# A change to a kernel

A Trainium2 kernel in Tile for eight cores. Each change is traced through the code before it is run; then its result is given, and at the end why.

## The inputs

From the reference program:

~~~python
D_MODEL = 1024
BATCH = 1
SEQ = 1024
DEPTH = 1
CHUNK = 64
Q_BLOCK = 128
HEAD_DIM = 64
FOX_HEADS = 8
SB_HEADS = 8
FOX_WIDTH = FOX_HEADS * HEAD_DIM
SB_WIDTH = SB_HEADS * HEAD_DIM
MIX_WIDTH = FOX_WIDTH + SB_WIDTH
IN_SPLITS = (FOX_WIDTH, FOX_WIDTH, FOX_WIDTH, FOX_WIDTH, FOX_HEADS,
             SB_WIDTH, SB_WIDTH, SB_WIDTH, SB_WIDTH)
IN_WIDTH = 4 * FOX_WIDTH + FOX_HEADS + 4 * SB_WIDTH
DEEPNORM_ALPHA = (2.0 * DEPTH) ** 0.25
DEEPNORM_BETA = (8.0 * DEPTH) ** -0.25
LN_EPS = 1e-5
kernel_name = "hybrid_fox_stickbreaking_deepnorm_adaln"
_drawn_inputs = setup_float32
def setup_float32(seed: int = 0) -> dict:
    key = jax.random.key(0)
    ks = jax.random.split(key, 16)
    x = jax.random.normal(ks[0], (BATCH, SEQ, D_MODEL), jnp.float32)
    c = jax.random.normal(ks[1], (BATCH, D_MODEL), jnp.float32)
    w_ada = jax.random.normal(ks[2], (DEPTH, D_MODEL, 3 * D_MODEL), jnp.float32) * (0.5 * D_MODEL ** -0.5)
    b_ada = 0.02 * jax.random.normal(ks[3], (DEPTH, 3 * D_MODEL), jnp.float32)
    col_scale = []
    for idx, w in enumerate(IN_SPLITS):
        is_value = idx in (2, 6)
        col_scale.append(jnp.full((w,), DEEPNORM_BETA if is_value else 1.0, jnp.float32))
    col_scale = jnp.concatenate(col_scale)
    w_in = jax.random.normal(ks[4], (DEPTH, D_MODEL, IN_WIDTH), jnp.float32) * (D_MODEL ** -0.5) * col_scale
    b_f = 2.0 + 0.5 * jax.random.normal(ks[5], (DEPTH, FOX_HEADS), jnp.float32)
    w_out = jax.random.normal(ks[6], (DEPTH, MIX_WIDTH, D_MODEL), jnp.float32) * (MIX_WIDTH ** -0.5) * DEEPNORM_BETA
    ln_g = 1.0 + 0.02 * jax.random.normal(ks[7], (DEPTH, D_MODEL), jnp.float32)
    ln_b = 0.02 * jax.random.normal(ks[8], (DEPTH, D_MODEL), jnp.float32)
    return {"x": x, "c": c, "w_ada": w_ada, "b_ada": b_ada, "w_in": w_in, "b_f": b_f,
            "w_out": w_out, "ln_g": ln_g, "ln_b": ln_b}
def setup_float32(seed=0):
    import zlib
    import numpy as np
    out = dict(_drawn_inputs(seed))
    spreads = {}
    factors = {'b_ada': 8.0, 'b_f': 64.0, 'ln_g': 8.19, 'ln_b': 8.56}
    for name, (base, spread) in spreads.items():
        noise = np.random.default_rng([zlib.crc32(name.encode()), seed]).standard_normal(out[name].shape)
        drawn = base * np.exp(spread * noise) if base else spread * noise
        out[name] = __import__('jax').numpy.asarray(drawn.astype(out[name].dtype))
    for name, factor in factors.items():
        out[name] = (out[name] * factor).astype(out[name].dtype)
    return out
def setup_inputs():
    return {k: jnp.asarray(v).astype(jnp.bfloat16) for k, v in setup_float32(0).items()}
~~~

## The kernel

This version passes the check below. Lines that stand in the diff are not repeated here, as marked.

~~~python
import contextlib
from concourse import mybir
import concourse.bass as bass
from concourse import dve_ops
from concourse.masks import make_identity
F32 = mybir.dt.float32
BF = mybir.dt.bfloat16
AF = mybir.ActivationFunctionType
ALU = mybir.AluOpType
ALPHA = 2.0 ** 0.25
EPS = 1e-5
NEG = -1e30
GROUPS = [list(range(8))]
PIECES = [(0, 512), (512, 768), (768, 1024)]
def input_shard_spec():
    cores = ("core_a", "core_b", "hbm")
    return {"c": (None, cores), "w_ada": (None, cores, None)}
def kernel(tc, ins, outs):
    nc = tc.nc
    ET = mybir.EngineType
# ... lines 21 to 27 stand in the diff
        _body(tc, nc, ins, outs[0], pid, sb, pa, pb, pc, es)
def _body(tc, nc, ins, out, pid, sb, pa, pb, pc, es):
    x, c, w_ada, b_ada = ins["x"], ins["c"], ins["w_ada"], ins["b_ada"]
    w_in, b_f, w_out = ins["w_in"], ins["b_f"], ins["w_out"]
    ln_g, ln_b = ins["ln_g"], ins["ln_b"]
    V, A, G, PE, SP = nc.vector, nc.scalar, nc.gpsimd, nc.tensor, nc.sync
# ... lines 34 to 40 stand in the diff
        return pc.tile([128, 512], dt, name=name, tag="C")
    def after(ins_, on):
        tc.add_manual_dep(ins_.ins, on.ins.name,
                          mybir.DependencyInfo(mybir.DependencyClass.Sync, mybir.DependencyReason.DATA), reason="queue order")
    def mm(out_, lhsT, rhs, start, stop=True, skip=False, **kw):
        return PE.matmul(out_, lhsT=lhsT, rhs=rhs, start=start, stop=stop, skip_group_check=skip, **kw)
    ccol = T([128, 1], BF, "ccol")
    A.dma_start(out=ccol[:], in_=c[0:1, :].rearrange("o p -> p o"))
    bada = T([24, 128], BF, "bada")
    A.dma_start(out=bada[:], in_=b_ada[0].rearrange("(t p) -> t p", p=128))
    xm = T([128, 1024], BF, "xm")
    for i in range(2):
        SP.dma_start(out=xm[:, i * 512:(i + 1) * 512], in_=x[0, bass.ds(pid * 128, 128), i * 512:(i + 1) * 512])
    wa = T([128, 3072], BF, "wa")
    SP.dma_start(out=wa[:, 0:2048], in_=w_ada[0, :, 0:2048])
    W = T([128, 8, 513], BF, "W")
    goff = {0: (0, 2056), 1: (512, 2568), 2: (1536, 3592), 3: (1024, 3080)}
    def loadw(g):
        return [SP.dma_start(
            out=W[:, :, g * 128 + s * 64: g * 128 + (s + 1) * 64],
            in_=w_in[0, :, bass.ds(pid * 64 + goff[g][s], 64)].rearrange("(t p) c -> p t c", p=128)) for s in range(2)]
# ... lines 62 to 98 stand in the diff
    tpc = PC("tpc", BF)
    PE.transpose(tpc[:, 0:24], bada[:], idb[0:24, 0:24])
# ... lines 101 to 144 stand in the diff
    SP.dma_start(out=bfc[:], in_=b_f[0:1, bass.ds(pid, 1)].to_broadcast([128, 1]))
    SP.dma_start(out=wa[:, 2048:3072], in_=w_ada[0, :, 2048:3072])
    loadw(2)
    wo = T([128, 8, 1024], BF, "wo")
# ... lines 149 to 245 stand in the diff
    for b in range(3):
# ... lines 247 to 304 stand in the diff
    def gmm(h, ts):
        if ts[0] == 0:
            gp[h] = PC(f"gp{h}")
# ... lines 308 to 327 stand in the diff
            if zdiag:
                mm(zp[:, 0:128], idh[a][64:128, :], mh2[a][64:128, :], False, skip=True)
        Lt = T([128, n2], BF, f"L_{h}_{j}")
        L[(h, j)] = Lt
        A.activation(Lt[:], zp[:, 0:n2], AF.Softplus)
        s0 = -3.0e38 if kc == 0 else mcol[:, i, 0:1]
        V.custom_op(dve_ops.TENSOR_TENSOR_REDUCE_ADD_MAX, out=junk[kc][:, 0:n1], in0=sp[:, 0:n1], in1=nfb[:, kc * 512:kc * 512 + n1],
# ... lines 335 to 467 stand in the diff
        V.bn_aggr(mv2[:], st2[:])
# ... lines 469 to 478 stand in the diff
        V.tensor_scalar(ve[:], va[:], -1.0, EPS / (ALPHA * ALPHA), op0=ALU.mult, op1=ALU.add)
        rs2 = T([128, 1], F32, f"rs2{i}")
        G.tensor_tensor(rs2[:], ve[:], mh[:], op=ALU.pow)
        t1 = T([128, cw], F32, f"t1{i}")
# ... lines 483 to 522 stand in the diff
~~~

## The check

Each version is built for the chip and then run in the instruction-level simulator with its race detector on. The run must end, and the outputs must be finite and agree with the reference within bounds. A version can fail by a data race, a semaphore race, a deadlock, NaN or inf, wrong values, a read of memory that it has not written, or a refusal by the build. The simulator fills memory that was never written with NaN and refuses most reads of bytes that still belong to an earlier tile. Tile gives a tile its slot at its first write; tiles of one tag take their slots in the order in which the code first writes them, while other ready work may be reordered; a deadlock over slots is found when the kernel is built.

## Change 1, to the kernel above

~~~diff
--- before.py
+++ after.py
@@ -21,7 +21,7 @@
     pid = nc.sync.partition_id()
     with contextlib.ExitStack() as es:
         sb = es.enter_context(tc.sbuf_pool(name="sb", bufs=1))
-        pa = es.enter_context(tc.psum_pool(name="pa", bufs=4))
+        pa = es.enter_context(tc.psum_pool(name="pa", bufs=2))
         pb = es.enter_context(tc.psum_pool(name="pb", bufs=3))
         pc = es.enter_context(tc.psum_pool(name="pc", bufs=1))
         es.enter_context(tc.manual_schedule(engines={ET.PE, ET.Activation, ET.DVE, ET.SP, ET.Pool}))
@@ -34,7 +34,7 @@
     def T(shape, dt, name):
         return sb.tile(shape, dt, name=name)
     def PA(name, dt=F32):
-        return pa.tile([128, 512], dt, name=name, tag="A")
+        return pa.tile([128, 2, 512], dt, name=name, tag="A")
     def PB(name, dt=F32):
         return pb.tile([128, 512], dt, name=name, tag="B")
     def PC(name, dt=F32):
@@ -62,37 +62,33 @@
     loadw(3)
     SP.dma_start(out=W[:, :, 512:513], in_=w_in[0, :, bass.ds(pid + 2048, 1)].rearrange("(t p) c -> p t c", p=128))
     loadw(0)
+    pieces = []
+    for i, (a0, a1) in enumerate(PIECES):
+        R = (a1 - a0) // 8
+        nt = 128 // R
+        pieces.append(dict(i=i, a0=a0, a1=a1, w=a1 - a0, h=a0 // 512, nj=a1 // 128, R=R, nt=nt, cw=1024 // nt,
+                           Y=T([128, a1 - a0], BF, f"Y{i}"), ya=T([128, 8, R], BF, f"ya{i}"),
+                           gat=T([128, 8, 1024 // nt], BF, f"gat{i}")))
+    allcol = T([128, 8, 16], F32, "allcol")
+    allgate = T([128, 8, 8], F32, "allgate")
+    uT = [T([128, 8, 4, 128], BF, f"uT{h}") for h in range(2)]
+    bufs = [allcol, uT[0], uT[1], allgate] + [p["ya"] for p in pieces] + [p["gat"] for p in pieces]
     idb = T([128, 128], BF, "idb")
     G.memset(idb[:], 0.0)
     G.affine_select(idb[:], idb[:], pattern=[[-1, 128]], compare_op=ALU.not_equal, fill=1.0, base=0, channel_multiplier=1)
     mh = T([128, 1], F32, "mh")
     G.memset(mh[:], -0.5)
-    allcol = T([128, 8, 16], F32, "allcol")
-    allgate = T([128, 8, 8], F32, "allgate")
-    uT = [T([128, 8, 4, 128], BF, f"uT{h}") for h in range(2)]
-    cc = es.enter_context(contextlib.ExitStack())
-    cx = cc.enter_context(tc.collective(replica_groups=GROUPS, shared_outs=[allcol[:], uT[0][:], uT[1][:], allgate[:]], sems=4))
-    qf = T([128, 1024], BF, "qf")
-    kf = T([128, 1024], BF, "kf")
-    qs = T([128, 1024], BF, "qs")
-    ks = T([128, 1024], BF, "ks")
-    vf = T([128, 8, 64], BF, "vf")
-    vs = T([128, 8, 64], BF, "vs")
-    ML = T([128, 8, 128], BF, "ML")
+    cx = es.enter_context(tc.collective(replica_groups=GROUPS, shared_outs=[b_[:] for b_ in bufs], sems=len(bufs)))
+    def exchange(k, src, **pat):
+        n_ = cx.remote_dma_broadcast_einops(bufs[k][:] if k not in (1, 2) else bufs[k][:].rearrange("p r t s -> p r (t s)"),
+                                            src, remote_sem=cx.sems[k], **pat)
+        return lambda: cx.wait_inc(cx.sems[k], n_, acquire=[bufs[k][:]])
     wrm = T([128, 512], BF, "wrm")
     V.memset(wrm[:], 0.0)
-    V.memset(ML[:], 0.0)
-    V.memset(qf[64:128, :], 0.0)
-    V.memset(kf[64:128, :], 0.0)
-    V.memset(kf[96:98, :], 1.0)
-    V.memset(qs[0:64, :], 0.0)
-    V.memset(ks[0:64, :], 0.0)
-    ones64 = T([128, 64], BF, "ones64")
-    V.memset(ones64[:], 1.0)
-    ones1 = T([1, 128], BF, "ones1")
-    V.memset(ones1[:], 1.0)
-    selS = T([128, 8, 32], BF, "selS")
-    V.memset(selS[:], 1.0)
+    def warm(n, name):
+        d_ = PC(name)
+        for _ in range(n):
+            mm(d_[:], wrm[:, 0:128], wrm[:], True)
     th = T([128, 1], F32, "th")
     cs = T([128, 1], BF, "cs")
     A.activation(th[:], ccol[:], AF.Tanh, scale=0.5)
@@ -101,44 +97,41 @@
     V.scalar_tensor_tensor(cs[:], th[:], 1.0, ccol[:], op0=ALU.add, op1=ALU.mult)
     bT = T([128, 24], F32, "bT")
     V.tensor_copy(bT[:], tpc[:, 0:24])
-    def warm(n):
-        dump = PC(f"dump{n}")
-        for _ in range(n):
-            mm(dump[:], wrm[:, 0:128], wrm[:], True)
-    warm(2)
-    def rstd_of(var_ap, eps, name):
-        ve = T([128, 1], F32, name + "e")
-        rs = T([128, 1], F32, name + "r")
-        V.tensor_scalar(ve[:], var_ap, eps, None, op0=ALU.add)
-        G.tensor_tensor(rs[:], ve[:], mh[:], op=ALU.pow)
-        return rs
+    ones64 = T([128, 64], BF, "ones64")
+    G.memset(ones64[:], 1.0)
+    ones1 = T([1, 128], BF, "ones1")
+    G.memset(ones1[:], 1.0)
+    selS = T([128, 8, 32], BF, "selS")
+    G.memset(selS[:], 1.0)
     G.affine_select(selS[:], selS[:], pattern=[[1, 8], [-1, 32]], compare_op=ALU.is_gt, fill=0.0, base=0, channel_multiplier=0)
     st = T([128, 2, 6], F32, "st")
     mv = T([128, 2], F32, "mv")
     for i in range(2):
         V.bn_stats(st[:, i, :], xm[:, i * 512:(i + 1) * 512])
     V.bn_aggr(mv[:], st[:].rearrange("p a b -> p (a b)"))
-    rs1 = rstd_of(mv[:, 1:2], EPS, "rs1")
+    ve1 = T([128, 1], F32, "ve1")
+    rs1 = T([128, 1], F32, "rs1")
+    V.tensor_scalar(ve1[:], mv[:, 1:2], EPS, None, op0=ALU.add)
+    G.tensor_tensor(rs1[:], ve1[:], mh[:], op=ALU.pow)
+    pm = PC("pm")
+    for j in range(16):
+        mm(pm[:, j:j + 1], wa[:, j * 128:(j + 1) * 128], cs[:], True)
     nmr = T([128, 1], F32, "nmr")
     xn = T([128, 1024], BF, "xn")
     xnT = [T([128, 512], BF, f"xnT{h}") for h in range(2)]
     V.scalar_tensor_tensor(nmr[:], mv[:, 0:1], -1.0, rs1[:], op0=ALU.mult, op1=ALU.mult)
     A.activation(xn[:, 512:1024], xm[:, 512:1024], AF.Identity, bias=nmr[:, 0:1], scale=rs1[:, 0:1])
     V.tensor_scalar(xn[:, 0:512], xm[:, 0:512], mv[:, 0:1], rs1[:, 0:1], op0=ALU.subtract, op1=ALU.mult)
-    pm = PC("pm")
+    col = T([128, 24], F32, "col")
+    V.tensor_scalar(col[:, 0:16], pm[:, 0:16], 0.5, None, op0=ALU.mult)
+    rcv_col = exchange(0, col[:, 0:16], repeat="R p f -> S p R f")
+    rcv_u = []
     for h in range(2):
         tp = PB(f"tp{h}", BF)
         for t in range(4):
             PE.transpose(tp[:, t * 128:(t + 1) * 128], xn[:, (h * 4 + t) * 128:(h * 4 + t + 1) * 128], idb[:])
-        if h == 0:
-            for j in range(16):
-                mm(pm[:, j:j + 1], wa[:, j * 128:(j + 1) * 128], cs[:], True)
         last_ev = V.tensor_copy(xnT[h][:], tp[:])
-    col = T([128, 24], F32, "col")
-    V.tensor_scalar(col[:, 0:16], pm[:, 0:16], 0.5, None, op0=ALU.mult)
-    inc1 = cx.remote_dma_broadcast_einops(uT[0][:].rearrange("p r t s -> p r (t s)"), xnT[0][:], remote_sem=cx.sems[1], repeat="R p f -> S p R f")
-    inc = cx.remote_dma_broadcast_einops(allcol[:], col[:, 0:16], remote_sem=cx.sems[0], repeat="R p f -> S p R f")
-    inc2 = cx.remote_dma_broadcast_einops(uT[1][:].rearrange("p r t s -> p r (t s)"), xnT[1][:], remote_sem=cx.sems[2], repeat="R p f -> S p R f")
+        rcv_u.append(exchange(1 + h, xnT[h][:], repeat="R p f -> S p R f"))
     for ins_ in loadw(1):
         after(ins_, last_ev)
     bfc = T([128, 1], BF, "bfc")
@@ -149,97 +142,106 @@
     wv = w_out[0].rearrange("(s r d) c -> s d r c", s=2, d=64)
     for s in range(2):
         SP.dma_start(out=wo[s * 64:(s + 1) * 64, :, :], in_=wv[s])
-    xr, lng, lnb = [], {}, {}
-    for i, (q0, q1) in enumerate(PIECES):
-        R = (q1 - q0) // 8
-        nt = 128 // R
-        cw = 1024 // nt
-        t_ = T([128, cw], BF, f"xr{i}")
+    lng, lnb = {}, {}
+    for p in pieces:
+        i, R, nt, cw = p["i"], p["R"], p["nt"], p["cw"]
+        p["xr"] = T([128, cw], BF, f"xr{i}")
         for e in range(nt):
-            SP.dma_start(out=t_[e * R:(e + 1) * R, :], in_=x[0, bass.ds(pid * R + q0, R), e * cw:(e + 1) * cw])
-        xr.append(t_)
+            SP.dma_start(out=p["xr"][e * R:(e + 1) * R, :], in_=x[0, bass.ds(pid * R + p["a0"], R), e * cw:(e + 1) * cw])
         if R not in lng:
             lng[R] = T([128, cw], BF, f"lng{R}")
             lnb[R] = T([128, cw], BF, f"lnb{R}")
             for e in range(nt):
                 SP.dma_start(out=lng[R][e * R:(e + 1) * R, :], in_=ln_g[0:1, e * cw:(e + 1) * cw].to_broadcast([R, cw]))
                 SP.dma_start(out=lnb[R][e * R:(e + 1) * R, :], in_=ln_b[0:1, e * cw:(e + 1) * cw].to_broadcast([R, cw]))
-    G.affine_select(ks[0:32, :].rearrange("p (b k) -> p b k", b=8), ks[0:32, :].rearrange("p (b k) -> p b k", b=8),
-                    pattern=[[-1, 8], [0, 128]], compare_op=ALU.not_equal, fill=-1.0, base=0, channel_multiplier=1)
-    ctri = T([128, 128], F32, "ctri")
-    G.memset(ctri[:], 1.0)
-    G.affine_select(ctri[:], ctri[:], pattern=[[1, 128]], compare_op=ALU.is_ge, fill=0.0, base=0, channel_multiplier=-1)
-    onesf = T([128, 128], F32, "onesf")
-    G.memset(onesf[:], 1.0)
-    idh = [T([128, 128], BF, f"idh{a}") for a in range(2)]
-    mh2 = [T([128, 128], BF, f"mh2{a}") for a in range(2)]
-    for a in range(2):
-        G.memset(idh[a][:], 0.0)
-        G.memset(mh2[a][:], 0.0)
-        for s in range(2):
-            r = slice(s * 64, s * 64 + 64)
-            G.affine_select(idh[a][r, :], idh[a][r, :], pattern=[[-1, 128]], compare_op=ALU.not_equal, fill=1.0, base=a * 64, channel_multiplier=1)
-        G.affine_select(mh2[a][0:64, :], mh2[a][0:64, :], pattern=[[-1, 128]], compare_op=ALU.is_ge, fill=NEG, base=a * 64, channel_multiplier=1)
-        G.affine_select(mh2[a][64:128, :], mh2[a][64:128, :], pattern=[[1, 128]], compare_op=ALU.is_gt, fill=NEG, base=-a * 64, channel_multiplier=-1)
-    idn = T([128, 128], BF, "idn")
-    G.memset(idn[:], 0.0)
-    G.affine_select(idn[:], idn[:], pattern=[[-1, 128]], compare_op=ALU.not_equal, fill=-1.0, base=0, channel_multiplier=1)
-    mF = T([128, 128], BF, "mF")
-    mS = T([128, 128], BF, "mS")
-    G.memset(mF[:], 0.0)
-    G.memset(mS[:], 0.0)
-    G.affine_select(mF[:], mF[:], pattern=[[1, 128]], compare_op=ALU.is_ge, fill=NEG, base=0, channel_multiplier=-1)
-    G.affine_select(mS[:], mS[:], pattern=[[1, 128]], compare_op=ALU.is_gt, fill=NEG, base=0, channel_multiplier=-1)
-    ntri = T([128, 128], BF, "ntri")
-    G.memset(ntri[:], -1.0)
-    G.affine_select(ntri[:], ntri[:], pattern=[[-1, 128]], compare_op=ALU.is_ge, fill=0.0, base=0, channel_multiplier=1)
-    pairM = {}
-    for R in lng:
-        nt = 128 // R
-        pairM[R] = T([128, 128], F32, f"pairM{R}")
-        G.memset(pairM[R][:], 0.0)
-        for k in range(-(nt - 1), nt):
-            G.affine_select(pairM[R][:], pairM[R][:], pattern=[[-1, 128]], compare_op=ALU.not_equal, fill=1.0 / nt, base=k * R, channel_multiplier=1)
-    cx.wait_inc(cx.sems[0], inc, acquire=[allcol[:]])
-    cx.wait_inc(cx.sems[1], inc1, acquire=[uT[0][:]])
-    cx.wait_inc(cx.sems[2], inc2, acquire=[uT[1][:]])
+    rcv_col()
+    for r_ in rcv_u:
+        r_()
     msum = T([128, 16], F32, "msum")
     V.tensor_reduce(msum[:], allcol[:].rearrange("p r j -> p j r"), axis=mybir.AxisListType.X, op=ALU.add)
+    sc1 = T([128, 8], F32, "sc1")
+    V.scalar_tensor_tensor(sc1[:], msum[:, 8:16], 1.0, bT[:, 8:16], op0=ALU.add, op1=ALU.add)
     shT = T([128, 8], BF, "shT")
     V.tensor_tensor(shT[:], msum[:, 0:8], bT[:, 0:8], op=ALU.add)
-    sc1 = T([128, 8], F32, "sc1")
-    V.scalar_tensor_tensor(sc1[:], msum[:, 8:16], 1.0, bT[:, 8:16], op0=ALU.add, op1=ALU.add)
     Wm = T([128, 8, 513], BF, "Wm")
-    def scalew(lo, hi):
+    def scalew(eng, lo, hi):
         for t in range(8):
-            V.tensor_scalar(Wm[:, t, lo:hi], W[:, t, lo:hi], sc1[:, t:t + 1], None, op0=ALU.mult)
+            eng.tensor_scalar(Wm[:, t, lo:hi], W[:, t, lo:hi], sc1[:, t:t + 1], None, op0=ALU.mult)
     bias = T([128, 3], F32, "bias")
     def biasof(gk):
         bp = PC(f"bp{gk}")
         for t in range(8):
             mm(bp[:, 0:1], W[:, t, gk * 128:(gk + 1) * 128], shT[:, t:t + 1], t == 0, t == 7)
         V.tensor_copy(bias[:, gk:gk + 1], bp[:, 0:1])
-    warm(8)
+    warm(2, "warm0")
     vbp = PC("vbp")
     for t in range(8):
         mm(vbp[0:1, 0:129], shT[:, t:t + 1], W[:, t, 384:513], t == 0, t == 7)
+    scalew(V, 384, 513)
+    scalew(G, 0, 128)
     vb = T([1, 3, 129], BF, "vb")
-    for i in range(3):
-        V.tensor_copy(vb[:, i, :], vbp[0:1, 0:129])
-    scalew(384, 513)
-    scalew(0, 128)
+    V.tensor_copy(vb[:], vbp[0:1, 0:129].rearrange("p (o c) -> p o c", o=1).to_broadcast([1, 3, 129]))
     biasof(0)
     qs8 = T([128, 1], F32, "qs8")
     V.tensor_scalar(qs8[:], bias[:, 0:1], 0.125, None, op0=ALU.mult)
+    warm(6, "warm1")
+    qa = T([128, 1024], BF, "qa")
+    ka = T([128, 1024], BF, "ka")
+    qf = T([128, 1024], BF, "qf")
+    kf = T([128, 1024], BF, "kf")
+    qs = T([128, 1024], BF, "qs")
+    ks = T([128, 1024], BF, "ks")
+    vf = T([128, 8, 64], BF, "vf")
+    vs = T([128, 8, 64], BF, "vs")
+    ML = T([128, 8, 128], BF, "ML")
+    NL = T([128, 8, 128], BF, "NL")
+    for t_ in (ks[0:64, :], ML[:], NL[:], qf[64:128, :], kf[64:128, :], qs[0:64, :]):
+        V.memset(t_, 0.0)
+    V.memset(kf[96:98, :], 1.0)
+    V.memset(qf[96:101, :], 1.0)
+    ctri = T([128, 128], F32, "ctri")
+    onesf = T([128, 128], F32, "onesf")
+    idf = T([128, 128], F32, "idf")
+    idn = T([128, 128], BF, "idn")
+    idh = [T([128, 128], BF, f"idh{a}") for a in range(2)]
+    mh2 = [T([128, 128], BF, f"mh2{a}") for a in range(2)]
+    mF = T([128, 128], BF, "mF")
+    mS = T([128, 128], BF, "mS")
+    ntri = T([128, 128], BF, "ntri")
+    pairM = {R: T([128, 128], F32, f"pairM{R}") for R in lng}
+    for t_, v_ in [(ctri, 1.0), (onesf, 1.0), (idf, 0.0), (idn, 0.0), (idh[0], 0.0), (idh[1], 0.0), (mh2[0], 0.0), (mh2[1], 0.0),
+                   (mF, 0.0), (mS, 0.0), (ntri, -1.0)] + [(m_, 0.0) for m_ in pairM.values()]:
+        V.memset(t_[:], v_)
+    ks8 = ks[0:32, :].rearrange("p (b k) -> p b k", b=8)
+    G.affine_select(ks8, ks8, pattern=[[-1, 8], [0, 128]], compare_op=ALU.not_equal, fill=-1.0, base=0, channel_multiplier=1)
+    G.affine_select(ctri[:], ctri[:], pattern=[[1, 128]], compare_op=ALU.is_ge, fill=0.0, base=0, channel_multiplier=-1)
+    G.affine_select(idn[:], idn[:], pattern=[[-1, 128]], compare_op=ALU.not_equal, fill=-1.0, base=0, channel_multiplier=1)
+    for a in range(2):
+        for s in range(2):
+            r = slice(s * 64, s * 64 + 64)
+            G.affine_select(idh[a][r, :], idh[a][r, :], pattern=[[-1, 128]], compare_op=ALU.not_equal, fill=1.0, base=a * 64, channel_multiplier=1)
+        G.affine_select(mh2[a][0:64, :], mh2[a][0:64, :], pattern=[[-1, 128]], compare_op=ALU.is_ge, fill=NEG, base=a * 64, channel_multiplier=1)
+        G.affine_select(mh2[a][64:128, :], mh2[a][64:128, :], pattern=[[1, 128]], compare_op=ALU.is_gt, fill=NEG, base=-a * 64, channel_multiplier=-1)
     vp = [PB(f"vp{b}") for b in range(3)]
-    for b in range(3):
-        n = 3 if b < 2 else 2
-        mm(vp[b][:, 0:n * 129], ones1[:], vb[:, 0:n, :].rearrange("p a b -> p (a b)"), True)
-    for half in range(2):
+    def vmm(half):
         for sti in range(8):
             b, i = divmod(sti, 3)
             for t in range(4 * half, 4 * half + 4):
                 mm(vp[b][:, i * 129:(i + 1) * 129], uT[half][:, sti, t % 4, :], Wm[:, t, 384:513], False, skip=True)
+    QK = [PA(f"qk{gk}") for gk in range(2)]
+    def qk(gk, ts):
+        for t in ts:
+            for h in range(2):
+                mm(QK[gk][:, h, :], Wm[:, t, gk * 128:(gk + 1) * 128], uT[t // 4][:, 4 * h:4 * h + 4, t % 4, :], t == 0, t == 7)
+    for b in range(3):
+        n = 3 if b < 2 else 2
+        mm(vp[b][:, 0:n * 129], ones1[:], vb[:, 0:n, :].rearrange("p a b -> p (a b)"), True)
+    vmm(0)
+    qk(0, range(0, 4))
+    vmm(1)
+    qk(0, range(4, 8))
+    scalew(G, 128, 256)
+    biasof(1)
     negb = T([128, 1], F32, "negb")
     V.tensor_scalar(negb[:], bfc[:], -1.0, None, op0=ALU.mult)
     nlf = T([128, 8], F32, "nlf")
@@ -247,58 +249,66 @@
         n = 3 if b < 2 else 2
         v3 = vp[b][:, 0:n * 129].rearrange("p (a b) -> p a b", b=129)
         A.activation(nlf[:, b * 3:b * 3 + n], v3[:, :, 128], AF.Softplus, bias=negb[:], scale=-1.0)
+    for b in range(3):
+        n = 3 if b < 2 else 2
+        v3 = vp[b][:, 0:n * 129].rearrange("p (a b) -> p a b", b=129)
         V.tensor_copy(vf[:, b * 3:b * 3 + n, :], v3[:, :, 0:64])
-        V.tensor_copy(vs[:, b * 3:b * 3 + n, :], v3[:, :, 64:128])
-    QK = [[PA(f"qk{gk}{h}") for h in range(2)] for gk in range(2)]
-    def qk(gk):
-        for t in range(8):
-            for h in range(2):
-                mm(QK[gk][h][:], Wm[:, t, gk * 128:(gk + 1) * 128], uT[t // 4][:, 4 * h:4 * h + 4, t % 4, :], t == 0, t == 7)
-    qk(0)
-    for h in range(2):
-        hs = slice(h * 512, (h + 1) * 512)
-        V.tensor_scalar(qf[0:64, hs], QK[0][h][0:64, :], bias[0:64, 0:1], 0.125, op0=ALU.add, op1=ALU.mult)
-        A.activation(qs[64:128, hs], QK[0][h][64:128, :], AF.Identity, bias=qs8[64:128, 0:1], scale=0.125)
-    scalew(128, 256)
-    biasof(1)
+        A.copy(vs[:, b * 3:b * 3 + n, :], v3[:, :, 64:128])
     nlx = T([128, 8], F32, "nlx")
     zer = T([128, 8], F32, "zer")
     V.memset(zer[:], 0.0)
     V.memset(nlx[:, 0:1], 0.0)
     V.tensor_tensor_scan(nlx[:, 1:8], nlf[:, 0:7], zer[:, 0:7], 0.0, op0=ALU.add, op1=ALU.add)
-    qk(1)
+    V.tensor_scalar(qa[:, 0:512], QK[0][:, 0, :], bias[:, 0:1], 0.125, op0=ALU.add, op1=ALU.mult)
+    A.activation(qa[:, 512:1024], QK[0][:, 1, :], AF.Identity, bias=qs8[:, 0:1], scale=0.125)
+    qk(1, range(0, 4))
     nfp = PC("nfp")
     mm(nfp[:, 0:8], ctri[:], nlf[:], True, False)
     mm(nfp[:, 0:8], onesf[:], nlx[:], False, True)
     nf = T([128, 8], F32, "nf")
+    r1 = T([128, 8], F32, "nr1")
+    r2 = T([128, 8], F32, "nr2")
+    nhl = T([128, 2, 8], BF, "nhl")
     V.tensor_copy(nf[:], nfp[:, 0:8])
-    nhi = T([128, 8], BF, "nhi")
-    nlo = T([128, 8], BF, "nlo")
-    V.tensor_copy(nhi[:], nf[:])
-    V.tensor_tensor(nlo[:], nf[:], nhi[:], op=ALU.subtract)
-    for h in range(2):
-        hs = slice(h * 512, (h + 1) * 512)
-        V.tensor_scalar(kf[0:64, hs], QK[1][h][0:64, :], bias[0:64, 1:2], None, op0=ALU.add)
-        A.activation(ks[64:128, hs], QK[1][h][64:128, :], AF.Identity, bias=bias[64:128, 1:2])
-    pg = PC("pg")
-    for j in range(8):
-        mm(pg[:, j:j + 1], wa[:, (16 + j) * 128:(17 + j) * 128], cs[:], True)
-    V.tensor_scalar(col[:, 16:24], pg[:, 0:8], 0.5, None, op0=ALU.mult)
-    inc3 = cx.remote_dma_broadcast_einops(allgate[:], col[:, 16:24], remote_sem=cx.sems[3], repeat="R p f -> S p R f")
-    cx.wait_inc(cx.sems[3], inc3, acquire=[allgate[:]])
-    cc.close()
+    V.tensor_copy(nhl[:, 0, :], nf[:])
+    V.tensor_tensor(r1[:], nf[:], nhl[:, 0, :], op=ALU.subtract)
+    V.tensor_copy(nhl[:, 1, :], r1[:])
+    V.tensor_tensor(r2[:], r1[:], nhl[:, 1, :], op=ALU.subtract)
+    G.tensor_copy(NL[:, :, 98], nhl[:, 0, :])
+    G.tensor_copy(NL[:, :, 99], nhl[:, 1, :])
+    G.tensor_copy(NL[:, :, 100], r2[:])
+    qk(1, range(4, 8))
     nfb = T([128, 1024], F32, "nfb")
     for h in range(2):
         nbp = PB(f"nbp{h}")
         for b in range(4):
             bl = h * 4 + b
-            mm(nbp[:, b * 128:(b + 1) * 128], nhi[:, bl:bl + 1].to_broadcast([128, 128]), idb[:], True, False)
-            mm(nbp[:, b * 128:(b + 1) * 128], nlo[:, bl:bl + 1].to_broadcast([128, 128]), idb[:], False, True)
+            for z in range(2):
+                mm(nbp[:, b * 128:(b + 1) * 128], nhl[:, z, bl:bl + 1].to_broadcast([128, 128]), idb[:], z == 0, z == 1)
         A.copy(nfb[:, h * 512:(h + 1) * 512], nbp[:])
-    scalew(256, 384)
+    V.tensor_scalar(ka[:, 0:512], QK[1][:, 0, :], bias[:, 1:2], None, op0=ALU.add)
+    A.activation(ka[:, 512:1024], QK[1][:, 1, :], AF.Identity, bias=bias[:, 1:2])
+    scalew(G, 256, 384)
     biasof(2)
     gb2 = T([128, 1], F32, "gb2")
     V.tensor_scalar(gb2[:], bias[:, 2:3], 0.5, None, op0=ALU.mult)
+    G.tensor_copy(qf[0:64, :], qa[0:64, :])
+    G.tensor_copy(qs[64:128, :], qa[64:128, :])
+    G.tensor_copy(kf[0:64, :], ka[0:64, :])
+    G.tensor_copy(ks[64:128, :], ka[64:128, :])
+    pg = PC("pg")
+    for j in range(8):
+        mm(pg[:, j:j + 1], wa[:, (16 + j) * 128:(17 + j) * 128], cs[:], True)
+    V.tensor_scalar(col[:, 16:24], pg[:, 0:8], 0.5, None, op0=ALU.mult)
+    exchange(3, col[:, 16:24], repeat="R p f -> S p R f")()
+    G.affine_select(mF[:], mF[:], pattern=[[1, 128]], compare_op=ALU.is_ge, fill=NEG, base=0, channel_multiplier=-1)
+    G.affine_select(mS[:], mS[:], pattern=[[1, 128]], compare_op=ALU.is_gt, fill=NEG, base=0, channel_multiplier=-1)
+    G.affine_select(ntri[:], ntri[:], pattern=[[-1, 128]], compare_op=ALU.is_ge, fill=0.0, base=0, channel_multiplier=1)
+    G.affine_select(idf[:], idf[:], pattern=[[-1, 128]], compare_op=ALU.not_equal, fill=1.0, base=0, channel_multiplier=1)
+    for R, m_ in pairM.items():
+        nt = 128 // R
+        for k in range(-(nt - 1), nt):
+            G.affine_select(m_[:], m_[:], pattern=[[-1, 128]], compare_op=ALU.not_equal, fill=1.0 / nt, base=k * R, channel_multiplier=1)
     gb = [T([128, 512], F32, f"gb{h}") for h in range(2)]
     gs = [T([128, 512], F32, f"gs{h}") for h in range(2)]
     gp = {}
@@ -308,20 +318,23 @@
         for t in ts:
             mm(gp[h][:], Wm[:, t, 256:384], uT[t // 4][:, 4 * h:4 * h + 4, t % 4, :], t == 0, t == 7)
         if ts[-1] == 7:
-            V.tensor_scalar(gb[h][:], gp[h][:], bias[:, 2:3], None, op0=ALU.add)
+            A.activation(gb[h][:], gp[h][:], AF.Identity, bias=bias[:, 2:3])
     L = {}
     mcol = T([128, 8, 2], F32, "mcol")
     junk = [T([128, 512], BF, f"junk{i}") for i in range(2)]
+    zhold = []
     def first(i, kc, h, j):
         n1 = min(512, (i + 1) * 128 - kc * 512)
         q0, q1 = max(j * 128, h * 512), (h + 1) * 512
         n2 = q1 - q0
         sp = PB(f"s1_{i}_{kc}")
-        zp = PA(f"z1_{h}_{j}")
+        if len(zhold) == 0:
+            zhold.extend([PA(f"z1_{h}_{j}")] * 2)
+        zp = zhold.pop()[:, len(zhold), :]
         sdiag = kc * 512 + n1 == (i + 1) * 128
         zdiag = q0 == j * 128
-        mm(sp[:, 0:n1], qf[0:64, i * 128:(i + 1) * 128], kf[0:64, kc * 512:kc * 512 + n1], True)
-        mm(zp[:, 0:n2], ks[64:128, j * 128:(j + 1) * 128], qs[64:128, q0:q1], True)
+        mm(sp[:, 0:n1], qa[0:64, i * 128:(i + 1) * 128], ka[0:64, kc * 512:kc * 512 + n1], True)
+        mm(zp[:, 0:n2], ka[64:128, j * 128:(j + 1) * 128], qa[64:128, q0:q1], True)
         for a in range(2):
             if sdiag:
                 mm(sp[:, n1 - 128:n1], idh[a][0:64, :], mh2[a][0:64, :], False, skip=True)
@@ -335,133 +348,128 @@
                     s0=s0, s1=1.0, accum_out=mcol[:, i, kc:kc + 1])
     def msplit(h):
         m = mcol[:, 4 * h:4 * h + 4, h]
-        r1 = T([128, 4], F32, f"r1_{h}")
+        r1_ = T([128, 4], F32, f"r1_{h}")
         mlv = ML[:, 4 * h:4 * h + 4, :]
         V.tensor_copy(mlv[:, :, 96], m)
-        V.tensor_tensor(r1[:], m, mlv[:, :, 96], op=ALU.subtract)
-        V.tensor_copy(mlv[:, :, 97], r1[:])
+        V.tensor_tensor(r1_[:], m, mlv[:, :, 96], op=ALU.subtract)
+        V.tensor_copy(mlv[:, :, 97], r1_[:])
     def mrow(h):
         mp = PC(f"mp{h}")
         for b in range(4):
             mm(mp[:, b * 128:(b + 1) * 128], ML[:, 4 * h + b, :], idn[:], True)
-        V.tensor_copy(qf[96:98, h * 512:(h + 1) * 512], mp[96:98, :])
+        A.copy(qf[96:98, h * 512:(h + 1) * 512], mp[96:98, :])
+    def nrow(h):
+        np_ = PC(f"nr{h}")
+        for b in range(4):
+            mm(np_[:, b * 128:(b + 1) * 128], NL[:, 4 * h + b, :], idb[:], True)
+        A.copy(kf[96:101, h * 512:(h + 1) * 512], np_[96:101, :])
+        G.memset(kf[96:98, h * 512:(h + 1) * 512], 1.0)
     def suffix(h):
         sp = PC(f"suf{h}")
         js = list(range(0 if h == 0 else 1, 4 * h + 4))
         started = set()
         for j in js:
             lo = max(j * 128 - h * 512, 0)
-            for qd in range(lo // 128, 4):
-                mm(sp[qd * 32:(qd + 1) * 32, 0:128], selS[:, j, :], L[(h, j)][:, qd * 128 - lo:qd * 128 - lo + 128],
-                   qd not in started, skip=True, tile_position=(0, qd * 32))
-                started.add(qd)
-        for qd in range(4):
-            V.tensor_copy(qs[0:8, h * 512 + qd * 128:h * 512 + (qd + 1) * 128], sp[qd * 32:qd * 32 + 8, 0:128])
+            for e in range(2):
+                l2 = max(lo, e * 256)
+                if l2 < (e + 1) * 256:
+                    mm(sp[e * 64:e * 64 + 32, l2 - e * 256:256], selS[:, j, :], L[(h, j)][:, l2 - lo:(e + 1) * 256 - lo],
+                       e not in started, skip=True, tile_position=(0, e * 64))
+                    started.add(e)
+        for e in range(2):
+            A.copy(qs[0:8, h * 512 + e * 256:h * 512 + (e + 1) * 256], sp[e * 64:e * 64 + 8, 0:256])
     p0 = [(0, 0, 0, 3), (1, 0, 0, 2), (2, 0, 0, 1), (3, 0, 0, 0)]
     p1 = [(4, 0, 1, 0), (4, 1, 1, 7), (5, 0, 1, 1), (5, 1, 1, 6), (6, 0, 1, 2), (6, 1, 1, 5), (7, 0, 1, 3), (7, 1, 1, 4)]
-    gmm(0, range(0, 4))
+    gmm(0, range(0, 8))
     for p in p0[:2]:
         first(*p)
-    gmm(0, range(4, 8))
+    nrow(0)
     for p in p0[2:]:
         first(*p)
     msplit(0)
     gmm(1, range(0, 4))
-    for p in p1[:3]:
+    for p in p1[:2]:
         first(*p)
     gmm(1, range(4, 8))
-    for p in p1[3:6]:
+    for p in p1[2:4]:
+        first(*p)
+    suffix(0)
+    for p in p1[4:6]:
         first(*p)
     mrow(0)
     for p in p1[6:]:
         first(*p)
+    nrow(1)
     msplit(1)
-    suffix(0)
     gsum = T([128, 8], F32, "gsum")
+    gT = T([128, 8], BF, "gT")
+    gall = T([128, 1024], BF, "gall")
+    wg = [T([128, 1024], BF, f"wg{r}") for r in range(8)]
     V.tensor_reduce(gsum[:], allgate[:].rearrange("p r j -> p j r"), axis=mybir.AxisListType.X, op=ALU.add)
     V.tensor_tensor(gsum[:], gsum[:], bT[:, 16:24], op=ALU.add)
-    gT = T([128, 8], BF, "gT")
     V.tensor_scalar(gT[:], gsum[:], 0.5 / ALPHA, None, op0=ALU.mult)
-    gall = T([128, 1024], BF, "gall")
-    wg = [T([128, 1024], BF, f"wg{r}") for r in range(8)]
     def gateall():
         for h in range(2):
             gtp = PB(f"gtp{h}")
             for r in range(4):
                 mm(gtp[:, r * 128:(r + 1) * 128], gT[:, 4 * h + r:4 * h + r + 1].to_broadcast([128, 128]), idb[:], True)
             V.tensor_copy(gall[:, h * 512:(h + 1) * 512], gtp[:])
-        for r in range(5):
+        for r in range(4):
             G.tensor_tensor(wg[r][:], wo[:, r, :], gall[:], op=ALU.mult)
-    pieces = []
-    for i, (a0, a1) in enumerate(PIECES):
-        pieces.append(dict(i=i, a0=a0, a1=a1, w=a1 - a0, h=a0 // 512, nj=a1 // 128, R=(a1 - a0) // 8,
-                           Y=T([128, a1 - a0], BF, f"Y{i}")))
-    def scores(pc_, j):
-        i, h = pc_["i"], pc_["h"]
-        q0, q1 = max(j * 128, pc_["a0"]), pc_["a1"]
+    def wgv():
+        for r in range(4, 8):
+            V.tensor_tensor(wg[r][:], wo[:, r, :], gall[:], op=ALU.mult)
+    def scores(p, j):
+        i, h = p["i"], p["h"]
+        q0, q1 = max(j * 128, p["a0"]), p["a1"]
         n = q1 - q0
         diag = q0 == j * 128
         if j == 0:
-            pc_["ofs"] = PB(f"ofs{i}")
-            pc_["rs"] = PB(f"rs{i}")
-        sp = PA(f"s2_{i}_{j}")
-        mm(sp[:, 0:n], kf[:, j * 128:(j + 1) * 128], qf[:, q0:q1], True)
+            p["ofs"] = PB(f"ofs{i}")
+            p["shared"] = p["w"] <= 256
+            p["rs"] = p["ofs"][:, 256:512] if p["shared"] else PB(f"rs{i}")[:, :]
+        sp = PA(f"se_{i}_{j}")
+        lo = q0 - max(j * 128, h * 512)
+        mm(sp[:, 0, 0:n], kf[:, j * 128:(j + 1) * 128], qf[:, q0:q1], True)
+        mm(sp[:, 1, 0:n], ks[:, j * 128:(j + 1) * 128], qs[:, q0:q1], True)
         if diag:
-            mm(sp[:, 0:128], idb[:], mF[:], False, skip=True)
-        P = T([128, n], BF, f"P_{i}_{j}")
-        A.activation(P[:], sp[:, 0:n], AF.Exp, bias=nf[:, j:j + 1])
-        ep = PA(f"e_{i}_{j}")
-        lo = q0 - max(j * 128, h * 512)
-        mm(ep[:, 0:n], ks[:, j * 128:(j + 1) * 128], qs[:, q0:q1], True)
-        mm(ep[:, 0:n], ntri[:], L[(h, j)][:, lo:lo + n], False, skip=True)
-        if diag:
-            mm(ep[:, 0:128], idb[:], mS[:], False, skip=True)
-        w = T([128, n], BF, f"w_{i}_{j}")
-        A.activation(w[:], ep[:, 0:n], AF.Exp)
-        pc_[j] = (P, w)
-    def pv(pc_, j):
-        P, w = pc_[j]
-        q0, q1 = max(j * 128, pc_["a0"]), pc_["a1"]
-        lo, wd = q0 - pc_["a0"], pc_["w"]
-        ofs, rs = pc_["ofs"], pc_["rs"]
-        mm(ofs[0:64, lo:wd], vf[:, j, :], P[:], j == 0, skip=True)
-        mm(ofs[64:128, lo:wd], vs[:, j, :], w[:], j == 0, skip=True)
-        hw = wd // 2
-        if lo < hw:
-            mm(rs[0:64, lo:hw], ones64[:], P[:, 0:hw - lo], j == 0, skip=True)
-        l2 = max(lo, hw)
-        mm(rs[64:128, l2 - hw:hw], ones64[:], P[:, l2 - lo:wd - lo], j == 0, skip=True)
-    def finish_attn(pc_):
-        i, wd, h = pc_["i"], pc_["w"], pc_["h"]
-        hw = wd // 2
-        go = pc_["a0"] - h * 512
+            mm(sp[:, 0, 0:128], idb[:], mF[:], False, skip=True)
+            mm(sp[:, 1, 0:128], idb[:], mS[:], False, skip=True)
+        mm(sp[:, 1, 0:n], ntri[:], L[(h, j)][:, lo:lo + n], False, skip=True)
+        Pw = T([128, 2, n], BF, f"Pw_{i}_{j}")
+        A.activation(Pw[:], sp[:, :, 0:n], AF.Exp)
+        p[j] = Pw
+    def pv(p, j):
+        Pw = p[j]
+        lo, wd = max(j * 128, p["a0"]) - p["a0"], p["w"]
+        ofs, rs = p["ofs"], p["rs"]
+        for b in range(lo // 128, wd // 128):
+            mm(rs[:, b:b + 1], Pw[:, 0, b * 128 - lo:(b + 1) * 128 - lo], ones64[:, 0:1], j == 0 and b == 0, skip=True)
+        st_ = j == 0 and not p["shared"]
+        mm(ofs[0:64, lo:wd], vf[:, j, :], Pw[:, 0, :], st_, skip=True)
+        mm(ofs[64:128, lo:wd], vs[:, j, :], Pw[:, 1, :], st_, skip=True)
+    def fin1(p):
+        i, nb = p["i"], p["w"] // 128
+        p["rc"] = T([128, nb], F32, f"rc{i}")
+        V.reciprocal(p["rc"][:], p["rs"][:, 0:nb])
+    def fin2(p):
+        i, wd, h = p["i"], p["w"], p["h"]
+        go = p["a0"] - h * 512
         gg = gs[h]
-        rc = T([64, wd], F32, f"rc{i}")
-        for s in range(2):
-            V.reciprocal(rc[:, s * hw:(s + 1) * hw], pc_["rs"][s * 64:(s + 1) * 64, 0:hw])
-        V.tensor_tensor(gg[0:64, go:go + wd], gg[0:64, go:go + wd], rc[:], op=ALU.mult)
-        V.tensor_tensor(pc_["Y"][:], pc_["ofs"][:, 0:wd], gg[:, go:go + wd], op=ALU.mult)
-        R = pc_["R"]
-        ya = T([128, 8, R], BF, f"ya{i}")
-        with tc.collective(replica_groups=GROUPS, shared_outs=[ya[:]], sems=1) as c_:
-            inc_ = c_.remote_dma_broadcast_einops(ya[:], pc_["Y"][:].rearrange("p (s f) -> p s f", s=8), remote_sem=c_.sems[0], rearrange="R P S F -> S P R F")
-            c_.wait_inc(c_.sems[0], inc_, acquire=[ya[:]])
-        pc_["ya"] = ya
-    def outproj(pc_):
-        i, R = pc_["i"], pc_["R"]
-        nt = 128 // R
-        cw = 1024 // nt
+        rb = p["rs"]
+        for b in range(wd // 128):
+            mm(rb[0:64, b * 128:(b + 1) * 128], p["rc"][:, b:b + 1].to_broadcast([128, 64]), idf[:], True)
+        V.tensor_tensor(gg[0:64, go:go + wd], rb[0:64, 0:wd], gg[0:64, go:go + wd], op=ALU.mult)
+        V.tensor_tensor(p["Y"][:], p["ofs"][:, 0:wd], gg[:, go:go + wd], op=ALU.mult)
+        exchange(4 + i, p["Y"][:].rearrange("p (s f) -> p s f", s=8), rearrange="R P S F -> S P R F")()
+    def outproj(p):
+        i, R, nt, cw = p["i"], p["R"], p["nt"], p["cw"]
         op = PC(f"op{i}")
-        pc_["op"] = op
-        mm(op[:, 0:cw], idb[:], xr[i][:], True, skip=True)
+        p["op"] = op
+        mm(op[:, 0:cw], idb[:], p["xr"][:], True, skip=True)
         for r in range(8):
             for e in range(nt):
-                mm(op[e * R:(e + 1) * R, 0:cw], pc_["ya"][:, r, :], wg[r][:, e * cw:(e + 1) * cw], False, skip=True, tile_position=(0, e * R))
-    def ln2(pc_):
-        i, R = pc_["i"], pc_["R"]
-        nt = 128 // R
-        cw = 1024 // nt
-        op = pc_["op"]
+                mm(op[e * R:(e + 1) * R, 0:cw], p["ya"][:, r, :], wg[r][:, e * cw:(e + 1) * cw], False, skip=True, tile_position=(0, e * R))
         st2 = T([128, 6], F32, f"st2{i}")
         mv2 = T([128, 2], F32, f"mv2{i}")
         V.bn_stats(st2[:], op[:, 0:cw])
@@ -469,10 +477,13 @@
         mq = T([128, 2], F32, f"mq{i}")
         V.tensor_copy(mq[:, 0:1], mv2[:, 0:1])
         V.scalar_tensor_tensor(mq[:, 1:2], mv2[:, 0:1], mv2[:, 0:1], mv2[:, 1:2], op0=ALU.mult, op1=ALU.add)
-        pp = PA(f"pp{i}")
-        mm(pp[:, 0:2], pairM[R][:], mq[:], True)
+        p["mq"] = mq
+    def ln2(p):
+        i, R, nt, cw, op = p["i"], p["R"], p["nt"], p["cw"], p["op"]
+        pp = op[:, cw:cw + 2] if cw < 512 else PA(f"pp{i}")[:, 0, 0:2]
+        mm(pp, pairM[R][:], p["mq"][:], True)
         m_ = T([128, 2], F32, f"mm{i}")
-        V.tensor_copy(m_[:], pp[:, 0:2])
+        V.tensor_copy(m_[:], pp)
         va = T([128, 1], F32, f"va{i}")
         V.scalar_tensor_tensor(va[:], m_[:, 0:1], m_[:, 0:1], m_[:, 1:2], op0=ALU.mult, op1=ALU.subtract)
         ve = T([128, 1], F32, f"ve{i}")
@@ -483,40 +494,40 @@
         V.scalar_tensor_tensor(t1[:], op[:, 0:cw], m_[:, 0:1], lng[R][:], op0=ALU.subtract, op1=ALU.mult)
         res = T([128, cw], BF, f"res{i}")
         V.scalar_tensor_tensor(res[:], t1[:], rs2[:, 0:1], lnb[R][:], op0=ALU.mult, op1=ALU.add)
-        gat = T([128, 8, cw], BF, f"gat{i}")
-        with tc.collective(replica_groups=GROUPS, shared_outs=[gat[:]], sems=1) as c_:
-            inc_ = c_.remote_dma_broadcast_einops(gat[:], res[:], remote_sem=c_.sems[0], repeat="R P F -> S P R F")
-            c_.wait_inc(c_.sems[0], inc_, acquire=[gat[:]])
-        ov = out[0, pc_["a0"]:pc_["a1"], :].rearrange("(r w) (e c) -> e w r c", r=8, e=nt)
+        exchange(4 + len(pieces) + i, res[:], repeat="R P F -> S P R F")()
+        ov = out[0, p["a0"]:p["a1"], :].rearrange("(r w) (e c) -> e w r c", r=8, e=nt)
         for e in range(nt):
-            (SP, A)[e % 2].dma_start(out=ov[e], in_=gat[e * R:(e + 1) * R, :, :])
+            SP.dma_start(out=ov[e], in_=p["gat"][e * R:(e + 1) * R, :, :])
     def tanhs():
         for h in range(2):
             tg = T([128, 512], F32, f"tg{h}")
             A.activation(tg[:], gb[h][:], AF.Tanh, scale=0.5)
             V.scalar_tensor_tensor(gs[h][:], tg[:], 1.0, gb[h][:], op0=ALU.add, op1=ALU.mult)
     units = [(p, j) for p in pieces for j in range(p["nj"])]
-    hooks = {1: lambda: (gateall(), mrow(1), suffix(1)), 2: tanhs}
     LAG = 2
-    tail = {}
-    for idx in range(len(units) + LAG):
+    todo = {}
+    def at(idx, f, *a_):
+        todo.setdefault(idx, []).append((f, a_))
+    at(1, gateall)
+    at(1, suffix, 1)
+    at(1, mrow, 1)
+    at(2, tanhs)
+    at(3, wgv)
+    idx = 0
+    while idx < len(units) + LAG or any(k >= idx for k in todo):
         if idx < len(units):
             scores(*units[idx])
-        if idx in hooks:
-            hooks[idx]()
-        if idx >= LAG:
+        if LAG <= idx < len(units) + LAG:
             p, j = units[idx - LAG]
             pv(p, j)
             if j == p["nj"] - 1:
-                finish_attn(p)
-                tail[idx + 3] = p
-        if idx == 3:
-            for r in range(5, 8):
-                V.tensor_tensor(wg[r][:], wo[:, r, :], gall[:], op=ALU.mult)
-        if idx in tail:
-            p = tail.pop(idx)
-            outproj(p)
-            ln2(p)
-    for idx in sorted(tail):
-        outproj(tail[idx])
-        ln2(tail[idx])
+                fin1(p)
+                last = p is pieces[-1]
+                at(idx + 1, fin2, p)
+                if last:
+                    at(idx + 2, warm, 8, "warm2")
+                at(idx + (3 if last else 7), outproj, p)
+                at(idx + (4 if last else 9), ln2, p)
+        for f, a_ in todo.pop(idx, []):
+            f(*a_)
+        idx += 1
~~~

### Trace

1. Hunks in order.
- Pools: `pa` bufs 4 to 2, PA tile to `[128, 2, 512]`.
- Prologue: `pieces`, `ya`, `gat` made early; one collective with ten semaphores; `exchange(k, ...)`; memsets moved; `ve1`, `rs1` named.
- Sends: `exchange(0)` before the transposes, 1 and 2 inside that loop.
- Projections: `qa`/`ka` hold whole projections; `vb` by broadcast; `scalew` partly on GpSimd; V/QK matmuls interleaved; `NL`, `nhl` new.
- Forget rows go into `kf[96:101]` through `nrow`; the Exp bias goes.
- `first` shares a PA tile through `zhold`; `suffix` has two halves; `scores` uses one two-bank tile.
- `rs` becomes column sums, for narrow pieces inside the `ofs` bank; `fin1`/`fin2` split; `pp` inside `op`.
- The unit loop has a `todo` table; output DMAs only on SP.

2. PSUM space. A PA tile is 2*512*4 = 4096 B, two banks; 2*2 + 3 + 1 = 8 banks, exactly the eight that exist. Each matmul takes one middle index, so 512 fp32 at most in one bank. `A.activation(Pw[:], sp[:, :, 0:n], AF.Exp)` reads only columns that both matmuls have written.

3. Semaphores and buffers. `bufs` = allcol, uT0, uT1, allgate, then ya 0-2 at 4-6 and gat 0-2 at 7-9. `exchange(4 + i)` reaches ya, `exchange(4 + len(pieces) + i)` = 7+i reaches gat. Each index is sent once and waited once, so no later send can fill an earlier count. The rearrange branch applies to k = 1, 2 only, which match xnT `[128, 512]`. On each core the send precedes its wait in the same order, so no cross-core cycle forms. No reset or reuse of a semaphore occurs, which the old nested contexts had.

4. Can the one-buffer tag C stall? Write order: tpc, pm, warm0, vbp, bp0, warm1, bp1, nfp, bp2, pg, gp0, nr0, gp1, suf0, mp0, nr1, suf1, mp1, then op0, op1, warm2, op2. gp0 is now done in one call; gp1's halves have only `first` between, which uses A and B. Units: 4 + 6 + 8 = 18. Piece 0 ends pv at idx 5: outproj 12, ln2 14. Piece 1 ends at 11: fin2 12, outproj 18, ln2 20. Piece 2 ends at 19: fin2 20, warm2 21, outproj 22, ln2 23. op1's last reads are in ln2 at 20, before warm2. No C tile begins while another is still owed work.

5. Tag B, three slots. `ofs0` and `rs0` are named at idx 0 but first written in pv at idx 2, after gtp0 and gtp1 at idx 1, which VectorE copies out. At idx 6 `ofs1` is written before `fin2(p0)`: live are rs0, ofs0, ofs1, exactly three. `ofs2` starts at idx 12, rs0 and ofs0 being free. Earlier, nbp0 needs a vp slot, and the vp reads by ScalarE and VectorE are coded before it and wait on nothing after it.

6. Tag A. `zhold.extend([...] * 2)`, then `zhold.pop()[:, len(zhold), :]` pops before taking the length: the first call gets bank 1, the second bank 0. Twelve calls use six tiles and leave none half used. QK0 and QK1 hold the two slots until qa and ka are made, coded before the first z tile. pp0 is at idx 14, with se tiles already read by Exp.

7. Is the shared bank sound? Pieces 1 and 2 have w = 256. At j = 0 the first write is `mm(rs[:, b:b + 1], ..., j == 0 and b == 0, ...)` with b = 0, covering all 128 partitions. The Trainium skill's PSUM page says such a first matmul clears written-bits over the whole 2 KiB bank for the quadrants written. Then column 257 and both ofs halves, with start False, overwrite on clear bits. Later j add. Matmuls complete in program order by the TensorE page, so the clear is first. For piece 0 rs has its own bank: columns 1-3 overwrite after column 0's clear, and ofs starts its own halves. A middle trip, piece 1, j = 5: lo = 128, b = 1 only, slice 0:128 of a 128-wide Pw. Correct.

8. Does `fin2` harm ofs? It writes `rb[0:64, b*128:...]` with start True in columns 256:512; bits of the ofs half clear but data stays, and no accumulation into that ofs follows. `V.reciprocal` read the sums in fin1 at the preceding trip. The matmul yields rc[n] on 64 rows, since `idf` is the identity set by memset and affine_select. `gg` times it, one PSUM input, is legal. The same reasoning covers `op[:, cw:cw + 2]`: 256+2 fits, and op[:, 0:256] is only read afterwards.

9. Forget term without bias. qf rows 96:101 are 1, rows 96, 97 then become -m by mrow; kf rows 96, 97 are 1 and 98-100 hold hi, mid, lo. nrow copies zeros into 96, 97 and `G.memset(kf[96:98, ...], 1.0)` follows as a tracked overwrite. Sum: s - m + nf, as the old bias gave. `nrow(0)`, `nrow(1)`, `mrow(0)` precede idx 0; `mrow(1)` and `suffix(1)` run at idx 1, before piece 1's first scores at idx 4. Rows 64:96 and 101:128 are zeroed on both sides.

10. `suffix`: h = 0, j = 3, lo = 384: e = 0 skipped, e = 1 writes columns 128:256 from L[0:128]. h = 1, j = 1: lo = 0, both halves start over 256 columns. The outputs start at partitions 0 and 64 and match `tile_position`. L(1,1) exists in p1. qs rows 0:8 get the result, rows 8:64 stay zero, ks rows 0:32 hold the -1 pattern.

11. Operands. GpSimd touches only SBUF: W, Wm, qa, ka, NL, nhl, r2, wo, gall and others. Partition starts are 0, 32, 64, 96. `first` pairs qa and ka at the same start partition. `vb` copies one 129-wide row three times, as the removed loop did. Question: "ve1" is both the new tile and `f"ve{i}"` for i = 1. Same shape and pool; if the name is the tag, the first is read for the last time by the early pow, so its slot is free at idx 20. "nr1" repeats across an SBUF and a PSUM pool; the printed lines show no uniqueness demand.

12. Largest SBUF users: wo 16 KiB, wg 16, uT 16, gat 16, Pw 18, the six q/k tiles 12, gates 12, W and Wm 16; the total stays far below 208 KiB.

13. Weighing: no fault was followed to a failure. The riskiest access is ofs written with start False in the bank shared with rs; the j = 0, b = 0 matmul closes it by clearing all four quadrants first. The repeated tile names leave a small doubt. The forecast is a pass.

Verdict before the run: it passes the check (chance of passing: 80 in 100).

### Result

The version passed the check.

## Why change 1 passed

A near version deadlocked:

~~~text
concourse.bass_interp.DeadlockException: Deadlock detected!
Tile ofs1_924 (needed by I-955, InstMatmult from kernel.py::46) is waiting for a slot of tag 'B' of pool 'pb' (bufs=3); all of that tag's slots are held by ofs0_832, rs0_833, rs1_925.
If the tiles on a line above must be live at the same time, raise bufs= for their tag or give some of them another tag.
Core 0, ins I-956, InstMatmult from kernel.py::46 deadlocked waiting for instruction I-955, InstMatmult from kernel.py::46 to start in instruction I-956
Core 0, ins I-957, InstMatmult from kernel.py::46 deadlocked waiting for instruction I-956, InstMatmult from kernel.py::46 to start in instruction I-957
[cut]
~~~

From that version to this one:

~~~diff
--- before.py
+++ after.py
@@ -427,5 +427,6 @@
         if j == 0:
             p["ofs"] = PB(f"ofs{i}")
-            p["rs"] = PB(f"rs{i}")
+            p["shared"] = p["w"] <= 256
+            p["rs"] = p["ofs"][:, 256:512] if p["shared"] else PB(f"rs{i}")[:, :]
         sp = PA(f"se_{i}_{j}")
         lo = q0 - max(j * 128, h * 512)
@@ -445,6 +446,7 @@
         for b in range(lo // 128, wd // 128):
             mm(rs[:, b:b + 1], Pw[:, 0, b * 128 - lo:(b + 1) * 128 - lo], ones64[:, 0:1], j == 0 and b == 0, skip=True)
-        mm(ofs[0:64, lo:wd], vf[:, j, :], Pw[:, 0, :], j == 0, skip=True)
-        mm(ofs[64:128, lo:wd], vs[:, j, :], Pw[:, 1, :], j == 0, skip=True)
+        st_ = j == 0 and not p["shared"]
+        mm(ofs[0:64, lo:wd], vf[:, j, :], Pw[:, 0, :], st_, skip=True)
+        mm(ofs[64:128, lo:wd], vs[:, j, :], Pw[:, 1, :], st_, skip=True)
     def fin1(p):
         i, nb = p["i"], p["w"] // 128
~~~

It holds because, on the trip where pieces 0 and 1 overlap, tag `B` needs exactly its three slots. Piece 0 ends `pv` at idx 5 and queues `at(idx + 1, fin2, p)`. At idx 6 the loop issues `pv` of piece 1's first unit before it runs `todo`. `fin2` for piece 0 still has to write `rs0` and read `ofs0`, so both stay held.

In the near version `PB(f"rs{i}")` gave piece 1 its own slot. `rs1` is written first and takes the third; `ofs1` then finds "held by ofs0_832, rs0_833, rs1_925". The `fin2` matmuls, whose result VectorE must read before `rs0` and `ofs0` are freed, stand behind I-955 on the same engine, whose order `manual_schedule` fixes as written. I-956 and I-957 waiting in a chain fit that.

Here `p["rs"] = p["ofs"][:, 256:512]` makes it one tile, so three are live. The first piece-1 matmul opens `ofs1`, and `st_` keeps the later `ofs` matmuls from clearing the sums' written-bits. That zero-region rule comes from the Trainium skill's PSUM page; the slot rule comes from the message.

The earlier kernel had two tiles per piece too, but `finish_attn(p)` followed the last `pv` in the same trip, before the next piece's first write.

On a chip. No chip run of this version is shown, and a pass in the simulator leaves that open.

The trace in hindsight. The forecast was right. Step 5 decided it: "live are rs0, ofs0, ofs1, exactly three". Recounted, piece 1's `pv` begins at idx 4 + 2 = 6, where `fin2` of piece 0 also falls, later in the trip. Step 7 closes the price of sharing: the j = 0, b = 0 matmul covers 128 partitions and clears the bank's bits before the `ofs` writes.

No step that decides the verdict is false. Step 3's remark that the old contexts reused or reset semaphores rests on nothing printed. Step 11's reading of the repeated names `ve1` and `nr1` was a guess; the result settles that both are accepted. Step 12's "far below 208 KiB" is too strong: the tiles it lists make 122 KiB, and those it leaves out, `L` with 9, `wa` with 6, `nfb` and the `t1` tiles with 4 each and many smaller ones, bring the sum to about 180 KiB; the build settles that it fits.

To carry over. When a change delays the work that frees a PSUM tile past the next unit's first writes on the same engine, count the tag's live slots at that trip in write order. If two sums that are open at once share a bank and quadrant to save a slot, check that none of their matmuls there but the first starts with a clear.
